# A change to a kernel

A Trainium2 kernel in Tile. Each change is traced through the code before it is run; then its result is given, and at the end why.

## The inputs

From the reference program:

~~~python
D_MODEL = 2048
BATCH = 1
SEQ = 256
DEPTH = 1
N_MIXERS = 4
MEM_LEN = 256
RMS_EPS = 1e-6
NEG = -1e30
BIG = 1e30
SSD_EXPAND = 2
SSD_D_INNER = SSD_EXPAND * D_MODEL
SSD_HEAD_DIM = 64
SSD_N_HEADS = SSD_D_INNER // SSD_HEAD_DIM
SSD_N_GROUPS = 8
SSD_HPG = SSD_N_HEADS // SSD_N_GROUPS
SSD_D_STATE = 128
SSD_CONV = 4
SSD_CHUNK = 128
SSD_CONV_DIM = SSD_D_INNER + 2 * SSD_N_GROUPS * SSD_D_STATE
SSD_IN_DIM = SSD_D_INNER + SSD_CONV_DIM + SSD_N_HEADS
NSA_HEAD_DIM = 128
NSA_N_HEADS = D_MODEL // NSA_HEAD_DIM
NSA_KV_GROUPS = 4
NSA_HPG = NSA_N_HEADS // NSA_KV_GROUPS
NSA_KV_DIM = NSA_KV_GROUPS * NSA_HEAD_DIM
NSA_CMP_BLOCK = 32
NSA_CMP_STRIDE = 16
NSA_CMP_HIDDEN = 256
NSA_SLC_BLOCK = 64
NSA_TOPK = 16
NSA_N_LOCAL = 2
NSA_WINDOW = 512
NSA_Q_BLOCK = 64
NSA_WIN_Q_BLOCK = 128
NSA_IN_DIM = NSA_N_HEADS * NSA_HEAD_DIM + 6 * NSA_KV_DIM + 3 * NSA_N_HEADS
SGU_CHUNK = 128
SGU_WIDTH = 2 * D_MODEL
SGU_GROUPS = 8
SGU_GROUP_DIM = SGU_WIDTH // SGU_GROUPS
XA_HEADS = 4
def setup_inputs(seed=0):
    out = dict(first_inputs(seed))
    for name, value in second_inputs(seed + 1).items():
        if name != "x":
            out[name + "_2"] = value
    return out
def setup_inputs(seed=0):
    import zlib
    import numpy as np
    out = dict(_drawn_inputs(seed))
    spreads = {}
    factors = {'ffn_conv_b': 3.42,
     'kv_norm_g_2': 8.0,
     'fgate_b_2': 64.0,
     'norm1_g_2': 5.354,
     'norm2_g_2': 8.0,
     'conv_b_2': 8.0,
     'final_g_2': 7.958}
    for name, (base, spread) in spreads.items():
        noise = np.random.default_rng([zlib.crc32(name.encode()), seed]).standard_normal(out[name].shape)
        drawn = base * np.exp(spread * noise) if base else spread * noise
        out[name] = __import__('jax').numpy.asarray(drawn.astype(out[name].dtype))
    for name, factor in factors.items():
        out[name] = (out[name] * factor).astype(out[name].dtype)
    return out
~~~

## The kernel

This version passes the check below. Parts that the changes do not touch are left out, as marked.

~~~python
import math
from contextlib import ExitStack
import concourse.bass as bass
import concourse.tile as tile
from concourse import mybir
from concourse._compat import with_exitstack
F32 = mybir.dt.float32
F32R = mybir.dt.float32r
I32 = mybir.dt.int32
AF = mybir.ActivationFunctionType
ALU = mybir.AluOpType
AX = mybir.AxisListType
PSUM = bass.MemoryType.PSUM
P = 128
T = 256
D = 2048
KD = D // P
SLAB = 1024
BPS = SLAB // P
EPS = 1e-6
NEG = -1e30
SSD_INNER = 4096
SSD_G = 8
SSD_H = 64
SSD_DIN = SSD_INNER + 2 * 1024
FFN_H = 5632
NF = FFN_H // P
N_BUCKETS = 32
MAX_DISTANCE = 128
def _cols(c0, n=P):
    return [(c0, n, 0)]
def outer(kt, n):
    return [(k, j) for k in range(kt) for j in range(n)]
def staggered(ks, n, tail=4):
    head, last = ks[: len(ks) - tail], ks[len(ks) - tail :]
    return [(k, j) for k in head for j in range(n)] + [(k, j) for j in range(n) for k in last]
OUT = (range(0, 5), range(5, 11), range(11, 16))
MIX_ORDER = [8, 9, 10, 11] + list(range(8)) + [12, 13, 14, 15]
def make_plan():
    plan = []
    def add(name, src, chunks, order):
        plan.append((name, src, chunks, order))
    def add_out(pre, src, ks, tail):
        for i, r in enumerate(OUT):
            add(f"{pre}{i}", src, [_cols(c * P) for c in r], staggered(ks, len(r), tail))
# ... lines 46 to 52 left out
        parts = [(f"z{g}_{j}", (4 * g + j) * P) for j in range(4)]
# ... lines 54 to 60 left out
    add_out("xo", "xa_w_o", list(range(4)), 0)
    def ffn(pre, up, down):
        add(f"{pre}up0", up, [_cols(0), _cols(FFN_H), _cols(P), _cols(FFN_H + P)], outer(KD, 4))
        for c in range(2, NF):
            add(f"{pre}g{c}", up, [_cols(c * P)], outer(KD, 1))
            add(f"{pre}v{c}", up, [_cols(FFN_H + c * P)], outer(KD, 1))
        add_out(f"{pre}dn", down, list(range(NF)), 4)
# ... lines 68 to 81 left out
    for i in MIX_ORDER:
        if i >= 8:
            add(f"bk{i - 8}", "w_in_2", [_cols(bk + (i - 8) * P)], outer(KD, 1))
            add(f"bq{i - 8}", "w_in_2", [_cols(bq + (i - 8) * P)], outer(KD, 1))
        else:
            add(f"aq{i}", "w_in_2", [_cols(aq + i * P)], outer(KD, 1))
    add_out("wo", "w_o_2", MIX_ORDER, 4)
    ffn("s", "w_up_2", "w_down_2")
    return plan
PLAN = make_plan()
NBLK = sum(len(g[3]) for g in PLAN)
NSLAB = -(-NBLK // BPS)
PCOLS = {}
_n = 0
for _name, _w in (
    [(k, KD) for k in ("gpre0", "gpre1", "gpre2", "gpost0", "gpost1", "gpost2", "gmem",
                       "n1", "n2", "fin")]
    + [("scw", 4 * 48), ("scb", 48), ("sD", 32), ("sng", 32),
       ("fcw", 3 * 88), ("fcb", 88), ("gcw", 3 * 88), ("gcb", 88), ("kvg", 2), ("fgb", 8)]
):
    PCOLS[_name] = (_n, _w)
    _n += _w
NPAR = _n
@with_exitstack
def net(ctx: ExitStack, tc: tile.TileContext, A: dict, out: bass.AP):
    nc = tc.nc
    V, S, G, TE = nc.vector, nc.scalar, nc.gpsimd, nc.tensor
    per = ctx.enter_context(tc.tile_pool(name="per", bufs=1, side="left"))
    dram = ctx.enter_context(tc.tile_pool(name="dram", bufs=1, space=bass.MemoryType.DRAM))
    psum = ctx.enter_context(tc.tile_pool(name="psum", bufs=1, space=PSUM))
    banks = {}
    def psum_banks(acc):
        banks.update(acc=list(range(acc)), sm=list(range(acc, 8)))
    def bank(kind):
        b = banks[kind].pop(0)
        banks[kind].append(b)
        return psum.tile([P, 512], F32, tag=f"b{b}", name=kind, bufs=1)
    def acc_ps():
        return bank("acc")
    def sm_ps():
        return bank("sm")
    psum_banks(5)
    cst = per.tile([P, 4, P], F32, tag="cst", name="cst")
    par = per.tile([P, NPAR], F32, tag="par", name="par")
    ident, upper, later, causal = (cst[:, i, :] for i in range(4))
    ones = per.tile([P, P], F32, tag="ones", name="ones")
    def pc(name, i, rows=slice(0, P)):
        c0, w = PCOLS[name]
        assert i < w
        return par[rows, c0 + i : c0 + i + 1]
    raws, slabs = [], []
    LOADS, splits = 4, [4]
    ahead = {}
    pos = [0]
    gi = [0]
    def next_block(n=1):
# ... lines 138 to 141 left out
        while len(raws) <= min(s + LOADS, NSLAB - 1):
            i = len(raws)
            raws.append(per.tile([P, SLAB], F32, tag="raw", name=f"raw{i}", bufs=5))
            if i in ahead:
                ahead[i]()
            step = SLAB // 2 if i == 0 else SLAB
            for c in range(0, SLAB, step):
                nc.sync.dma_start(raws[i][:, c : c + step], A["w"][i][:, c : c + step])
        while len(slabs) <= min(s + splits[0], NSLAB - 1):
            i = len(slabs)
            sp = per.tile([P, 2, SLAB], F32R, tag="split", name=f"sp{i}", bufs=5)
            step = SLAB // 2 if i == 0 else SLAB
            for c in range(0, SLAB, step):
                sl = slice(c, c + step)
                S.activation(sp[:, 0, sl], raws[i][:, sl], AF.Copy)
                V.tensor_tensor(sp[:, 1, sl], raws[i][:, sl], sp[:, 0, sl], op=ALU.subtract)
            slabs.append(sp)
        sp = slabs[s]
        return sp[:, 0, o * P : (o + n) * P], sp[:, 1, o * P : (o + n) * P]
    waiting = []
    def after(n, fn):
        waiting.append((pos[0] + n, fn))
    def due():
        while waiting and waiting[0][0] <= pos[0]:
            waiting.pop(0)[1]()
    def take(name):
        g = PLAN[gi[0]]
        assert g[0] == name, (g[0], name)
        gi[0] += 1
        return len(g[2]), g[3]
    def proj(name, act, evac, mid=None, each=None, wide=True, early=0):
        n, order = take(name)
        ps, left, started = {}, {}, set()
        for k, j in order:
            left[j] = left.get(j, 0) + 1
        last = {j: left[j] for j in left}
        done, seen = [], set()
        rows = list(dict.fromkeys(k for k, _ in order))
        for k, j in order:
            i = rows.index(k)
            for r in rows[i : i + 1 + early] if early else ():
                act(r)
            hi, lo = next_block()
            a = act(k)
            if each is not None and k not in seen:
                each(k)
            seen.add(k)
            if j not in ps:
                ps[j] = acc_ps()
            first = left[j] == last[j]
            left[j] -= 1
            if wide:
                TE.matmul(ps[j], hi, a.rearrange("p a t -> p (a t)"), start=first, stop=False)
            else:
                for c in range(2):
                    TE.matmul(ps[j][:, :T], hi, a[:, c], start=first and c == 0, stop=False)
            TE.matmul(ps[j][:, :T], lo, a[:, 0], start=False, stop=left[j] == 0)
            due()
            if left[j] == 0:
                if mid is None:
                    evac(j, ps[j])
                else:
                    done.append(j)
        if mid is not None:
            mid()
            for j in done:
                evac(j, ps[j])
    def total(ps, rows=None, dst=None):
        b = per.tile([P, T], F32, tag="tb", name="tb", bufs=3)
        S.activation(b, ps[:, T:], AF.Copy)
        if dst is None:
            dst = per.tile([P, T], F32, tag="ts", name="ts", bufs=3)
        V.tensor_tensor(dst, ps[:, :T], b, op=ALU.add)
        if rows is not None:
            V.tensor_tensor(dst, dst, rows, op=ALU.mult)
        return dst
    def times(ps, rows):
        dst = per.tile([P, T], F32, tag="ts", name="ts", bufs=3)
        V.tensor_tensor(dst, ps[:, :T], rows, op=ALU.mult)
        return dst
    def proj_tm(name, act, evac):
        n, order = take(name)
        kt = order[-1][0] + 1
        ps = [acc_ps(), acc_ps()]
        for k in range(kt):
            hi, lo = next_block(4)
            a = act(k)
            for t in range(2):
                sl = slice(t * P, (t + 1) * P)
                TE.matmul(ps[t], a[:, 0, sl], hi, start=k == 0, stop=False)
                TE.matmul(ps[t], a[:, 0, sl], lo, start=False, stop=False)
                TE.matmul(ps[t], a[:, 1, sl], hi, start=False, stop=k == kt - 1)
            due()
        for t in range(2):
            evac(t, ps[t])
    def keep_warm(n, lhs, rhs):
        p = sm_ps()
        for _ in range(n):
            TE.matmul(p[:, : rhs.shape[-1]], lhs, rhs, start=True, stop=True)
    def row(name, bufs=3):
        return per.tile([P, T], F32, tag="row", name=name, bufs=bufs)
    def rstd_ps(sq, dim, eps, name, warm=(0, 0)):
        ps = sm_ps()
        for i, q in enumerate(sq):
            for t in range(2):
                TE.matmul(ps[:, t : t + 1], q[:, t * P : (t + 1) * P], ones[:, 0:1],
                          start=i == 0 and t == 0, stop=i == len(sq) - 1 and t == 1)
        if warm[0]:
            keep_warm(warm[0], ones, sq[-1][:, :P])
        def c2(n):
            return per.tile([P, 2], F32, tag=n, name=f"{name}_{n}", bufs=2)
        v, hv, y, t = c2("r_v"), c2("r_hv"), c2("r_y"), c2("r_t")
        V.tensor_scalar(v, ps[:, 0:2], 1.0 / dim, eps, op0=ALU.mult, op1=ALU.add)
        V.tensor_scalar(y.bitcast(I32), v.bitcast(I32), -0.5, float(0x5F3759DF),
                        op0=ALU.mult, op1=ALU.add)
        V.tensor_scalar(hv, v, -0.5, None, op0=ALU.mult)
        for _ in range(3):
            for i in range(2):
                c = slice(i, i + 1)
                V.scalar_tensor_tensor(t[:, c], y[:, c], hv[:, c], y[:, c],
                                       op0=ALU.mult, op1=ALU.mult)
            V.scalar_tensor_tensor(y, t, 1.5, y, op0=ALU.add, op1=ALU.mult)
        p2 = sm_ps()
        for i in range(2):
            TE.transpose(p2[:, i * P : (i + 1) * P], y[:, i : i + 1].broadcast_to([P, P]), ident)
        if warm[1]:
            keep_warm(warm[1], y[:, 0:1].broadcast_to([P, P]), ones)
        return y, p2[:, :T]
    def rstd(sq, dim, eps, name):
        y, ps = rstd_ps(sq, dim, eps, name)
        return y, to_row(ps, name)
    def to_row(ps, name):
        r = row(f"{name}_row")
        S.activation(r, ps, AF.Copy)
        return r
    def split(dst, src, gain=None):
        if gain is None:
            S.activation(dst[:, 0], src, AF.Copy)
            V.tensor_tensor(dst[:, 1], src, dst[:, 0], op=ALU.subtract)
        else:
            S.activation(dst[:, 0], src, AF.Copy, scale=gain)
            V.scalar_tensor_tensor(dst[:, 1], src, gain, dst[:, 0], op0=ALU.mult, op1=ALU.subtract)
    def htile(name):
        return per.tile([P, 2, T], F32R, tag="h", name=name, bufs=16)
    def fly(name):
        return per.tile([P, 2, T], F32R, tag="fly", name=name, bufs=6)
    class Squares:
        def __init__(self, name, n, alone=2):
            self.n, self.alone, self.i = n, alone, 0
            self.acc = [per.tile([P, T], F32, tag="sqa", name=f"{name}{c}", bufs=3)
                        for c in range(2)]
            self.tiles = list(self.acc) if n > 2 else []
        def add(self, src):
            i = self.i
            self.i += 1
            if i < 2 and self.n > 2:
                S.activation(self.acc[i], src, AF.Square)
                return
            q = per.tile([P, T], F32, tag="sq", name="sq", bufs=3)
            S.activation(q, src, AF.Square)
            if i >= self.n - self.alone:
                self.tiles.append(q)
            else:
                a = self.acc[i % 2]
                V.tensor_tensor(a, a, q, op=ALU.add)
        def rstd(self, *args):
            return rstd(self.sums(), *args)
        def sums(self):
            assert self.i == self.n
            return self.tiles
    def parts(tiles):
        return lambda k: tiles[k]
    def onfly(src, gain=None):
        have = {}
        def act(k):
            if k not in have:
                have[k] = fly(f"fly{k}")
                split(have[k], src(k), None if gain is None else gain(k))
            return have[k]
        return act
    yg_stack, ssd_stack = ExitStack(), ExitStack()
    sp = ssd_stack.enter_context(
        tc.tile_pool(name="ssd", bufs=1, side="left", reuse_waits="tile"))
    dta = sp.tile([P, 2, SSD_H], F32, tag="dta", name="dta")
    xin_stack = ExitStack()
    xin = xin_stack.enter_context(tc.tile_pool(name="xin", bufs=1, side="right"))
    x0 = [xin.tile([P, 2, T], F32, tag=f"x{i}", name=f"x{i}") for i in range(8)]
    assert PCOLS["gpre0"][0] == 0
    nc.sync.dma_start(par[:, :KD], A["par"][:, :KD])
    for i in range(8):
        ahead[i] = lambda i=i: nc.sync.dma_start(x0[i], A["x"][:, 2 * i : 2 * i + 2, :])
    V.memset(ones, 1.0)
    keep_warm(12, ones, ones)
    warm = per.tile([P, 1], F32, tag="warm", name="warm")
    S.activation(warm, ones[:, :1], AF.Tanh)
    ahead[8] = lambda: nc.sync.dma_start(cst, A["cst"])
    ahead[9] = lambda: nc.sync.dma_start(par[:, KD:], A["par"][:, KD:])
    ahead[10] = lambda: nc.sync.dma_start(dta, A["dta"])
    xh, st, s0 = [], {}, {}
    def x_part(k):
        if k == len(xh):
            xh.append(htile(f"xh{k}"))
            split(xh[k], x0[k // 2][:, k % 2, :], pc("gpre0", k))
        return xh[k]
    def x_norm():
        s = Squares("x0", KD)
        for k in range(KD):
            s.add(x0[k // 2][:, k % 2, :])
        st["col"], st["row"] = s.rstd(D, EPS, "x0")
    proj("s0", x_part, lambda j, ps: s0.update({j: ps}), mid=x_norm, wide=False)
    xin_stack.close()
    c0, _ = PCOLS["scw"]
    half = per.tile([P, 1], F32, tag="half", name="half")
# ... lines 355 to 357 left out
    def conv4_silu(dst, ps, c, narrow=True):
        u = (times if narrow else total)(ps, xrow)
        a = sp.tile([P, T], F32, tag="cv", name="cv", bufs=3)
        S.activation(a, u, AF.Identity, scale=pc("scw", 3 * 48 + c), bias=pc("scb", c))
        for sh in (1, 2, 3):
            V.scalar_tensor_tensor(a[:, sh:], u[:, : T - sh], pc("scw", (3 - sh) * 48 + c),
                                   a[:, sh:], op0=ALU.mult, op1=ALU.add)
        th = sp.tile([P, T], F32, tag="th", name="th", bufs=2)
        S.activation(th, a, AF.Tanh)
        V.scalar_tensor_tensor(dst, th, 1.0, a, op0=ALU.add, op1=ALU.mult)
    def z_gate(dst, ps, narrow=True):
        u = (times if narrow else total)(ps, xrow)
        th = sp.tile([P, T], F32, tag="th", name="thz", bufs=2)
        S.activation(th, u, AF.Tanh, scale=0.5)
        V.scalar_tensor_tensor(dst, th, 1.0, u, op0=ALU.add, op1=ALU.mult)
    def softplus(dst, x, tmp, sign):
        ab, e, r, s2, q = tmp
        V.tensor_scalar(ab, x, -1.0, None, op0=ALU.mult)
# ... lines 376 to 386 left out
        V.tensor_tensor(dst, ab, q, op=ALU.add)
    dtm = sp.tile([P, 2, SSD_H], F32, tag="dtm", name="dtm")
    acs = sp.tile([P, 2, SSD_H], F32, tag="acs", name="acs")
    dte = sp.tile([P, SSD_H], F32, tag="dte", name="dte")
    csd = dram.tile([SSD_H, T], F32, name="csd")
    eat = sp.tile([P, SSD_H], F32, tag="eat", name="eat")
    def steps(raw):
        n = SSD_H
        w = sp.tile([P, 8, 2, n], F32, tag="R", name="w", bufs=2)
# ... lines 396 to 400 left out
            V.scalar_tensor_tensor(y[:, c], p[:, c * n : (c + 1) * n], st["col"][:, c : c + 1],
                                   dta[:, 0], op0=ALU.mult, op1=ALU.add)
        softplus(dtm, y, [w[:, c] for c in range(5)], 1.0)
        S.activation(dta[:, 1], dta[:, 1], AF.Exp)
        atm = sp.tile([P, 2, n], F32, tag="atm", name="atm")
# ... lines 406 to 408 left out
    def decays(atm):
        n = SSD_H
        cs = sp.tile([n, T], F32, tag="R", name="cs", bufs=2)
# ... lines 412 to 423 left out
    def group_tiles(g):
        return (sp.tile([P, T], F32, tag="Bm", name=f"Bm{g}", bufs=2),
                sp.tile([P, T], F32, tag="Cm", name=f"Cm{g}", bufs=2),
                sp.tile([P, 4, T], F32, tag="xs", name=f"xs{g}", bufs=2))
    xrow = sp.tile([P, T], F32, tag="xrow", name="xrow")
    V.tensor_copy(xrow, st["row"])
    tiles0 = Bm, Cm, xs = group_tiles(0)
    dt_raw = sp.tile([SSD_H, T], F32, tag="dtr", name="dtr")
# ... lines 432 to 439 left out
    ygp = yg_stack.enter_context(
        tc.tile_pool(name="ygp", bufs=1, side="right", reuse_waits="tile"))
    yg = [ygp.tile([P, 4, T], F32, tag=f"yg{g}", name=f"yg{g}") for g in range(SSD_G)]
    ysq = Squares("ysq", 32)
    for g in range(SSD_G):
# ... lines 445 to 458 left out
        cb = sp.tile([P, 2, P], F32, tag="cb", name="cb", bufs=1)
        V.tensor_tensor(cb, p[:, :T].rearrange("p (c l) -> p c l", c=2),
                        upper.unsqueeze(1).broadcast_to([P, 2, P]), op=ALU.mult)
        M = []
        for c in range(2):
            m = sp.tile([P, 8, P], F32, tag="R", name=f"R{g}_{c}", bufs=2)
# ... lines 465 to 474 left out
        for c in range(2):
# ... lines 476 to 478 left out
            xd = sp.tile([P, 8, 64], F32, tag="xdt", name="xdt", bufs=3)
# ... lines 480 to 485 left out
        Bt = sp.tile([P, P], F32, tag="Bt", name="Bt", bufs=1)
        S.activation(Bt, p[:, :P], AF.Copy)
        xde = sp.tile([P, 8, 64], F32, tag="xde", name="xde", bufs=1)
# ... lines 489 to 493 left out
        prev = sp.tile([P, 512], F32, tag="prev", name="prev", bufs=1)
        S.activation(prev, p, AF.Copy)
        yt = []
        for c in range(2):
# ... lines 498 to 501 left out
            y = sp.tile([P, 512], F32, tag="yt", name="yt", bufs=3)
# ... lines 503 to 507 left out
            if c == 0:
                p = sm_ps()
                TE.matmul(p, Cm[:, P:], prev, start=True, stop=True)
                yo = sp.tile([P, 8, 64], F32, tag="yo", name="yo", bufs=1)
# ... lines 512 to 514 left out
        for i in range(2):
            p = sm_ps()
            for j in (2 * i, 2 * i + 1):
                for c in range(2):
                    o = (j % 2) * T + c * P
                    TE.transpose(p[:, o : o + P], yt[c][:, j * P : (j + 1) * P], ident)
            for j in (2 * i, 2 * i + 1):
                t = sp.tile([P, T], F32, tag="cv", name="yx", bufs=3)
                V.scalar_tensor_tensor(t, xs[:, j, :], pc("sD", 4 * g + j),
                                       p[:, (j % 2) * T : (j % 2 + 1) * T],
                                       op0=ALU.mult, op1=ALU.add)
# ... lines 526 to 528 left out
    xp = ctx.enter_context(tc.tile_pool(name="xp", bufs=1, side="left", reuse_waits="tile"))
    X = [xp.tile([P, 4, T], F32, tag=f"X{i}", name=f"X{i}") for i in range(4)]
    def m4tile(name):
        return xp.tile([P, 4, T], F32, tag="m", name=name, bufs=4)
    def of4(tiles, k):
        return tiles[k // 4][:, k % 4, :]
    memr = [m4tile(f"mem{i}") for i in range(4)]
    for i in range(4):
        G.dma_start(memr[i], A["mem"][:, 4 * i : 4 * i + 4, :])
    for i in range(4):
        G.dma_start(X[i], A["x"][:, 4 * i : 4 * i + 4, :])
    _, yrow = ysq.rstd(SSD_INNER, 4 * EPS, "yn")
    mh, mst = [], {}
    msq = Squares("msq", KD)
    def memory(k):
        h = htile(f"mh{k}")
        split(h, of4(memr, k), pc("gmem", k))
        mh.append(h)
        msq.add(of4(memr, k))
        if k == KD - 1:
            mst["col"], mst["row"] = msq.rstd(D, EPS, "mem")
    def sublayer_out(pre, act, rows, gpost, side=None, wide=True):
        m = {}
        s = Squares(pre + "sq", KD)
        for i, r in enumerate(OUT):
            def ev(j, ps):
                k = r[j]
                if k // 4 not in m:
                    m[k // 4] = m4tile(f"{pre}m{k}")
                t = total(ps, rows) if wide else ps[:, :T]
                s.add(t)
                S.activation(of4(m, k), t, AF.Copy, scale=pc(gpost, k))
            if side is not None and i == 1:
                psum_banks(6)
            if i == 2:
                splits[0] = 3
            each = None
            if side is not None and i == 0:
                def each(k):
                    if k >= 8 and k % 2 == 0 and (k - 8) // 2 < KD - 4:
                        side((k - 8) // 2)
            if side is not None and i == 1:
                def each(k):
                    if k < 4:
                        side(KD - 4 + k)
            proj(f"{pre}{i}", act(), ev, each=each, wide=wide, early=2)
        return m, s
    def residual(m, s, gpre, name, tile_of, warm=(0, 0)):
        _, r_ps = rstd_ps(s.sums(), D, EPS, name + "r", warm)
        hs, r_sb = [], []
        def upto(k):
            while len(hs) <= k:
                a = len(hs)
                b = a + (1 if a < 2 else 2)
                x, mm = (t[a // 4][:, a % 4 : a % 4 + b - a, :] for t in (X, m))
                r = r_sb[0] if r_sb else r_ps
                V.tensor_tensor(mm, mm, r.unsqueeze(1).broadcast_to([P, b - a, T]), op=ALU.mult)
                V.tensor_tensor(x, x, mm, op=ALU.add)
                if a == 1:
                    r_sb.append(to_row(r_ps, name + "r"))
                for i in range(a, b):
                    h = tile_of(f"{name}{i}")
                    split(h, of4(X, i), pc(gpre, i))
                    hs.append(h)
            return hs[k]
        return upto
    def x_stats(name, st):
        def mid():
            s = Squares(f"{name}sq", KD)
            for k in range(KD):
                s.add(of4(X, k))
            st["col"], st["row"] = s.rstd(D, EPS, name)
        return mid
    m, osq = sublayer_out(
        "so", lambda: onfly(lambda k: of4(yg, k), lambda k: pc("sng", k)), yrow, "gpost0", memory)
    yg_stack.close()
    xa_stack = ExitStack()
    ap = xa_stack.enter_context(
        tc.tile_pool(name="xa", bufs=1, side="right", reuse_waits="tile"))
    hs = residual(m, osq, "gpre1", "ha",
                  lambda n: ap.tile([P, 2, T], F32R, tag="ha", name=n, bufs=16))
    kt = m4tile("xkt")
    vt = m4tile("xvt").rearrange("p (t c) m -> p t (c m)", t=2)
    proj("xk", parts(mh), lambda j, ps: total(ps, mst["row"], kt[:, j, :]), each=lambda k: hs(max(0, k - 2)))
    st = {}
    qx = {}
    def ev(j, ps):
        qx[j] = total(ps, st["row"], ap.tile([P, T], F32, tag="q", name=f"q{j}", bufs=4))
    proj("xq", hs, ev, mid=x_stats("xa", st), early=2)
    scale = P ** -0.5
    oh, pts = [], []
    for h in range(4):
        p = sm_ps()
        for t in range(2):
            TE.matmul(p[:, t * T : (t + 1) * T], qx[h][:, t * P : (t + 1) * P], kt[:, h, :],
                      start=True, stop=True)
        mx = ap.tile([P, 2], F32, tag="mx", name="mx", bufs=2)
        V.tensor_reduce(out=mx, in_=p.rearrange("p (t m) -> p t m", t=2), axis=AX.X, op=ALU.max)
        V.tensor_scalar(mx, mx, -scale, None, op0=ALU.mult)
        e = ap.tile([P, 2, T], F32, tag="e", name="e", bufs=2)
        sm = ap.tile([P, 2], F32, tag="smm", name="smm", bufs=2)
        for t in range(2):
            S.activation(e[:, t, :], p[:, t * T : (t + 1) * T], AF.Exp, bias=mx[:, t : t + 1],
                         scale=scale, accum_out=sm[:, t : t + 1])
        V.reciprocal(sm, sm)
        for t in range(2):
            V.tensor_scalar(e[:, t, :], e[:, t, :], sm[:, t : t + 1], None, op0=ALU.mult)
        p = sm_ps()
        for mt in range(2):
            for t in range(2):
                TE.transpose(p[:, mt * T + t * P : mt * T + (t + 1) * P],
                             e[:, t, mt * P : (mt + 1) * P], ident)
        pt = ap.tile([P, 2, T], F32, tag="pt", name="pt", bufs=4)
        S.activation(pt.rearrange("p a b -> p (a b)"), p, AF.Copy)
        pts.append(pt)
    proj_tm("xv", parts(mh),
            lambda t, ps: S.activation(vt[:, t, :], ps, AF.Copy, scale=mst["col"][:, t : t + 1]))
    for h in range(4):
        p = sm_ps()
        for mt in range(2):
            TE.matmul(p[:, :T], vt[:, mt, h * P : (h + 1) * P], pts[h][:, mt, :],
                      start=mt == 0, stop=mt == 1)
        f = fly(f"xo{h}")
        split(f, p[:, :T])
        oh.append(f)
    m, osq = sublayer_out("xo", lambda: parts(oh), None, "gpost1", wide=False)
    xa_stack.close()
    def ffn(pre, hs, cw, cb, side=None):
        stack = ExitStack()
        hp = stack.enter_context(
            tc.tile_pool(name=pre + "hp", bufs=1, side="right", reuse_waits="tile"))
        hid = {}
        st = {}
        gate = {}
        def conv3(ps, c):
            u = total(ps, st["row"])
            a = hp.tile([P, T], F32, tag="a", name="a", bufs=3)
            S.activation(a, u, AF.Identity, scale=pc(cw, 2 * 88 + c), bias=pc(cb, c))
            for sh in (1, 2):
                V.scalar_tensor_tensor(a[:, sh:], u[:, : T - sh], pc(cw, (2 - sh) * 88 + c),
                                       a[:, sh:], op0=ALU.mult, op1=ALU.add)
            return a
        def ev_gate(c, ps):
            a = conv3(ps, c)
            gate[c] = hp.tile([P, T], F32, tag="gt", name="gt", bufs=2)
            S.activation(gate[c], a, AF.Silu)
        def ev_val(c, ps):
            a = conv3(ps, NF + c)
            hid[c] = hp.tile([P, T], F32, tag=f"hid{c}", name=f"hid{c}")
            V.tensor_tensor(hid[c], gate[c], a, op=ALU.mult)
        proj(f"{pre}up0", hs, lambda j, ps: (ev_val if j % 2 else ev_gate)(j // 2, ps),
             mid=x_stats(pre, st), early=2)
        if side is not None:
            side()
        for c in range(2, NF):
            proj(f"{pre}g{c}", hs, lambda _, ps: ev_gate(c, ps))
            proj(f"{pre}v{c}", hs, lambda _, ps: ev_val(c, ps))
        return stack, hid
    bd2 = dram.tile([8, P, 384], F32, name="bd2")
    def position_bias():
        t5 = fly("t5").bitcast(F32).rearrange("p a t -> p (a t)")
        G.dma_start(t5[:N_BUCKETS, :392], A["t5"])
        p = sm_ps()
        TE.matmul(p[:8, :384], t5[:N_BUCKETS, 384:392], t5[:N_BUCKETS, :384], start=True, stop=True)
        bvec = fly("bvec").bitcast(F32).rearrange("p a t -> p (a t)")[:8, :384]
        S.activation(bvec, p[:8, :384], AF.Copy)
        bd = dram.tile([8, 384], F32, name="bd")
        G.dma_start(bd, bvec)
        G.dma_start(bd2, bass.AP(tensor=bd.tensor, offset=bd[0:1].offset,
                                 ap=[[384, 8], [0, P], [1, 384]]))
    hs = residual(m, osq, "gpre2", "hf", htile, (10, 8))
    fstack, hid = ffn("f", hs, "fcw", "fcb", position_bias)
    m, osq = sublayer_out("fdn", lambda: onfly(lambda k: hid[k]), None, "gpost2")
    fstack.close()
    hs = residual(m, osq, "n1", "hm", htile, (10, 8))
    psum_banks(5)
    mx_stack = ExitStack()
    mp = mx_stack.enter_context(
        tc.tile_pool(name="mix", bufs=1, side="right", reuse_waits="tile"))
    st = {}
    cm = mp.tile([P, 384], F32, tag="cm", name="cm")
    V.memset(cm[:, P:T], 0.0)
    V.tensor_copy(cm[:, :P], causal)
    V.tensor_copy(cm[:, T:], causal)
    HALF = ((0, P), (P, 384))
    cd = dram.tile([8, T], F32, name="cd")
    cum = mp.tile([P, 2, 8], F32, tag="cum", name="cum")
    kidx = mp.tile([P, T], F32, tag="kidx", name="kidx")
    wtm = mp.tile([P, 2, P], F32, tag="wtm", name="wtm")
    sel = mp.tile([P, 384], F32, tag="sel", name="sel")
    V.tensor_copy(sel, cm)
    def idx_scores(i, ps):
        q = total(ps, st["row"])
        def scores():
            for hh in range(2):
                h = 2 * i + hh
                r = slice(hh * 64, hh * 64 + 64)
                p = sm_ps()
                TE.matmul(p[:, :P], q[r, :P], kidx[r, :P], start=True, stop=True)
                TE.matmul(p[:, P:384], q[r, P:], kidx[r, :], start=True, stop=True)
                rl = mp.tile([P, 384], F32, tag="rl", name="rl", bufs=2)
                S.activation(rl, p[:, :384], AF.Relu, scale=0.125)
                for t, (a, b) in enumerate(HALF):
                    V.scalar_tensor_tensor(sel[:, a:b], rl[:, a:b], wtm[:, t, 64 + h : 65 + h],
                                           sel[:, a:b], op0=ALU.mult, op1=ALU.add)
        after(8, scores)
    craw, ckv = {}, {}
    def latents(j, ps):
        craw[j] = total(ps, st["row"], mp.tile([P, T], F32, tag="craw", name="craw", bufs=2))
        if j == 1:
            s = Squares("csq", 2)
            for k in range(2):
                s.add(craw[k])
            _, crow = s.rstd(256, EPS, "ckv")
            for k in range(2):
                V.scalar_tensor_tensor(craw[k], craw[k], pc("kvg", k), crow,
                                       op0=ALU.mult, op1=ALU.mult)
                ckv[k] = fly(f"ckv{k}")
                split(ckv[k], craw[k])
    def misc(ps):
        ms = total(ps, st["row"], mp.tile([P, T], F32, tag="rl", name="ms", bufs=2))
        V.tensor_copy(kidx[:64], ms[:64])
        S.dma_start(kidx[64:], ms[:64])
        p = sm_ps()
        for t in range(2):
            TE.transpose(p[:, t * P : (t + 1) * P], ms[:, t * P : (t + 1) * P], ident)
        S.activation(wtm.rearrange("p a b -> p (a b)"), p[:, :T], AF.Copy)
        V.tensor_scalar(wtm[:, :, 64:80], wtm[:, :, 64:80], 0.25, None, op0=ALU.mult)
        y = mp.tile([P, 2, 8], F32, tag="fy", name="fy")
        c0, _ = PCOLS["fgb"]
        V.tensor_tensor(y, wtm[:, :, 96:104],
                        par[:, c0 : c0 + 8].unsqueeze(1).broadcast_to([P, 2, 8]), op=ALU.add)
        lf = mp.tile([P, 2, 8], F32, tag="lf", name="lf")
        tmp = mp.tile([P, 5, 2, 8], F32, tag="lgt", name="lgt")
        softplus(lf, y, [tmp[:, c] for c in range(5)], -1.0)
        V.tensor_scalar(lf, lf, -1.0, None, op0=ALU.mult)
        p = sm_ps()
        TE.matmul(p[:, :8], upper, lf[:, 0, :], start=True, stop=True)
        TE.matmul(p[:, 8:16], ones, lf[:, 0, :], start=True, stop=False)
        TE.matmul(p[:, 8:16], upper, lf[:, 1, :], start=False, stop=True)
        V.tensor_copy(cum.rearrange("p a b -> p (a b)"), p[:, :16])
        p = sm_ps()
        TE.matmul(p[:8, :P], lf[:, 0, :], upper, start=True, stop=True)
        TE.matmul(p[:8, P:T], lf[:, 0, :], ones, start=True, stop=False)
        TE.matmul(p[:8, P:T], lf[:, 1, :], upper, start=False, stop=True)
        cums = mp.tile([8, T], F32, tag="rl", name="cums", bufs=2)
        V.tensor_copy(cums, p[:8, :T])
        G.dma_start(cd, cums)
    def ev(j, ps):
        if j < 2:
            latents(j, ps)
        elif j == 2:
            misc(ps)
        else:
            idx_scores(0, ps)
    proj("kv", hs, ev, mid=x_stats("mx", st), early=2)
    for c in range(1, 8):
        proj(f"iq{c}", hs, lambda _, ps: idx_scores(c, ps))
    tbias = []
    for i in range(4):
        tbias.append(per.tile([P, 2, T], F32, tag="fly", name=f"tbias{i}", bufs=6))
        G.dma_start(tbias[i], bass.AP(tensor=bd2.tensor,
                                      offset=bd2[0:1].offset + 2 * i * P * 384 + P - 1,
                                      ap=[[383, P], [P * 384, 2], [1, T]]))
    vb = mp.tile([P, 2, 1024], F32, tag="vb", name="vb")
    for c in range(2):
        proj_tm(f"bv{c}", hs,
                lambda t, ps: S.activation(vb[:, t, c * 512 : (c + 1) * 512], ps, AF.Copy,
                                           scale=st["col"][:, t : t + 1]))
    m8 = mp.tile([P, 2, 8], F32, tag="m8", name="m8")
    for _ in range(8):
# ... lines 800 to 805 left out
    ka = mp.tile([P, 8, T], F32, tag="ka", name="ka")
    va = mp.tile([P, 2, 1024], F32, tag="va", name="va")
# ... lines 808 to 813 left out
    def attend(i, ps, k, v, bias, op):
        q = total(ps, st["row"])
        lt = [None]
        def scores():
            p = sm_ps()
            TE.matmul(p[:, :P], q[:, :P], k[:, :P], start=True, stop=True)
            TE.matmul(p[:, P:384], q[:, P:], k, start=True, stop=True)
            l = lt[0] = mp.tile([P, 384], F32, tag="lg", name="lg", bufs=2)
            V.scalar_tensor_tensor(l, p[:, :384], scale, bias, op0=ALU.mult, op1=op)
            mx = mp.tile([P, 2], F32, tag="mxx", name="mxx", bufs=2)
            sm = mp.tile([P, 2], F32, tag="smx", name="smx", bufs=2)
            for t, (a, b) in enumerate(HALF):
                V.tensor_reduce(out=mx[:, t : t + 1], in_=l[:, a:b], axis=AX.X, op=ALU.max)
            V.tensor_scalar(mx, mx, -1.0, None, op0=ALU.mult)
            for t, (a, b) in enumerate(HALF):
                S.activation(l[:, a:b], l[:, a:b], AF.Exp, bias=mx[:, t : t + 1],
                             accum_out=sm[:, t : t + 1])
            V.reciprocal(sm, sm)
            for t, (a, b) in enumerate(HALF):
                V.tensor_scalar(l[:, a:b], l[:, a:b], sm[:, t : t + 1], None, op0=ALU.mult)
            after(15, result)
        def result():
# ... lines 836 to 839 left out
            pt = mp.tile([P, 384], F32, tag="ptx", name="ptx", bufs=2)
# ... lines 841 to 848 left out
    for i in MIX_ORDER:
        h = i % 8
        vs = slice(h * P, (h + 1) * P)
        bias = mp.tile([P, 384], F32, tag="bias", name="bias", bufs=3)
        if i >= 8:
            cb = mp.tile([P, T], F32, tag="cumb", name="cumb", bufs=2)
# ... lines 855 to 859 left out
            kb = mp.tile([P, T], F32, tag="kb", name="kb", bufs=2)
            proj(f"bk{h}", hs, lambda _, ps: total(ps, st["row"], kb))
            proj(f"bq{h}", hs,
                 lambda _, ps: attend(i, ps, kb, vb[:, :, vs], bias, ALU.subtract))
        else:
            for t, (a, b) in enumerate(HALF):
                V.tensor_tensor(bias[:, a:b], tbias[h // 2][:, h % 2, P - t * P :],
                                sel[:, a:b], op=ALU.add)
            proj(f"aq{h}", hs,
                 lambda _, ps: attend(i, ps, ka[:, h, :], va[:, :, vs], bias, ALU.add))
    hs = []
    for i, r in enumerate(OUT):
        def ev(j, ps):
            k = r[j]
            V.tensor_tensor(of4(X, k), of4(X, k), total(ps), op=ALU.add)
            h = htile(f"h2_{k}")
            split(h, of4(X, k), pc("n2", k))
            hs.append(h)
        if i == 1:
            psum_banks(6)
        proj(f"wo{i}", onfly(lambda k: of4(mix, k)), ev, early=2)
    mx_stack.close()
    fstack, hid = ffn("s", parts(hs), "gcw", "gcb")
    s = Squares("fin", KD)
    o = {}
    for i, r in enumerate(OUT):
        def ev(j, ps):
            k = r[j]
            V.tensor_tensor(of4(X, k), of4(X, k), total(ps), op=ALU.add)
            s.add(of4(X, k))
            if k // 4 not in o:
                o[k // 4] = m4tile(f"o{k // 4}")
            S.activation(of4(o, k), of4(X, k), AF.Copy, scale=pc("fin", k))
        proj(f"sdn{i}", onfly(lambda k: hid[k]), ev, early=2)
    _, frow = s.rstd(D, EPS, "fin")
    for i in range(8):
        t = o[i // 2][:, i % 2 * 2 : i % 2 * 2 + 2, :]
        V.tensor_tensor(t, t, frow.unsqueeze(1).broadcast_to([P, 2, T]), op=ALU.mult)
        (nc.sync if i % 2 else S).dma_start(out[:, 2 * i : 2 * i + 2, :], t)
    fstack.close()
    assert gi[0] == len(PLAN)
def _pack_weights(np, src):
    w = np.zeros((NSLAB, P, SLAB), np.float32)
    b = 0
    for _, name, chunks, order in PLAN:
        m = src[name]
        for k, j in order:
            s, o = divmod(b, BPS)
            for c0, n, d0 in chunks[j]:
                w[s, :, o * P + d0 : o * P + d0 + n] = m[k * P : (k + 1) * P, c0 : c0 + n]
            b += 1
    return w
def _cm(np, v):
    v = np.asarray(v)
    return v.reshape(-1, v.shape[-1] // P, P).transpose(2, 0, 1).reshape(P, -1)
def _bucket(np):
    n = np.arange(256)
    exact = N_BUCKETS // 2
    nf = np.maximum(n, 1).astype(np.float32)
    large = exact + (np.log(nf / exact) / math.log(MAX_DISTANCE / exact)
                     * (N_BUCKETS - exact)).astype(np.int32)
    return np.where(n < exact, n, np.minimum(large, N_BUCKETS - 1))
def _arrays(np, i):
# ... lines 923 to 941 left out
    for name, (c0, w) in PCOLS.items():
        if name == "fgb":
            v = np.broadcast_to(f["fgate_b_2"][0], (P, 8))
        else:
            v = _cm(np, cols[name])
        par[:, c0 : c0 + w] = v
# ... lines 948 to 956 left out
    def tok(a):
        return np.ascontiguousarray(a[0].T.reshape(KD, P, T).transpose(1, 0, 2))
    return {
        "w": _pack_weights(np, src),
# ... lines 961 to 964 left out
        "mem": tok(f["mem"]),
        "t5": np.concatenate([onehot, f["t5_table_2"]], 1),
    }
def kernel(**inputs):
    import numpy as np
    import concourse.bacc as bacc
    from concourse.bass_utils import run_bass_kernel_spmd
    arrays = _arrays(np, inputs)
    nc = bacc.Bacc("TRN2", target_bir_lowering=False, num_devices=1)
    aps = {
        k: nc.dram_tensor(k, v.shape, mybir.dt.from_np(v.dtype), kind="ExternalInput").ap()
        for k, v in arrays.items()
    }
    out = nc.dram_tensor("out", (P, KD, T), F32, kind="ExternalOutput").ap()
    with tile.TileContext(nc) as tc:
        net(tc, aps, out)
    r = run_bass_kernel_spmd(nc, [arrays], core_ids=[0])
    o = np.asarray(r.results[0]["out"])
    return np.ascontiguousarray(o.transpose(1, 0, 2).reshape(D, T).T)[None]
~~~

## The check

Each version is built for the chip and then run in the instruction-level simulator with its race detector on. The run must end, and the outputs must be finite and agree with the reference within bounds. A version can fail by a data race, a semaphore race, a deadlock, NaN or inf, wrong values, a read of memory that it has not written, or a refusal by the build. The simulator fills memory that was never written with NaN and refuses most reads of bytes that still belong to an earlier tile. Tile gives a tile its slot at its first write; tiles of one tag take their slots in the order in which the code first writes them, while other ready work may be reordered; a deadlock over slots is found when the kernel is built.

## Change 1, to the kernel above

~~~diff
--- before.py
+++ after.py
@@ -162,16 +162,16 @@
     def after(n, fn):
         waiting.append((pos[0] + n, fn))
     def due():
-        while waiting and waiting[0][0] <= pos[0]:
-            waiting.pop(0)[1]()
+        while any(w[0] <= pos[0] for w in waiting):
+            waiting.pop(min(range(len(waiting)), key=lambda i: waiting[i][0]))[1]()
     def take(name):
         g = PLAN[gi[0]]
         assert g[0] == name, (g[0], name)
         gi[0] += 1
         return len(g[2]), g[3]
-    def proj(name, act, evac, mid=None, each=None, wide=True, early=0):
+    def proj(name, act, evac, mid=None, each=None, wide=True, early=0, delay=0):
         n, order = take(name)
-        ps, left, started = {}, {}, set()
+        ps, left = {}, {}
         for k, j in order:
             left[j] = left.get(j, 0) + 1
         last = {j: left[j] for j in left}
@@ -203,9 +203,15 @@
                 else:
                     done.append(j)
         if mid is not None:
-            mid()
-            for j in done:
-                evac(j, ps[j])
+            finish = mid()
+            def rest():
+                finish()
+                for j in done:
+                    evac(j, ps[j])
+            if delay:
+                after(delay, rest)
+            else:
+                rest()
     def total(ps, rows=None, dst=None):
         b = per.tile([P, T], F32, tag="tb", name="tb", bufs=3)
         S.activation(b, ps[:, T:], AF.Copy)
@@ -347,7 +353,9 @@
         s = Squares("x0", KD)
         for k in range(KD):
             s.add(x0[k // 2][:, k % 2, :])
-        st["col"], st["row"] = s.rstd(D, EPS, "x0")
+        def finish():
+            st["col"], st["row"] = s.rstd(D, EPS, "x0")
+        return finish
     proj("s0", x_part, lambda j, ps: s0.update({j: ps}), mid=x_norm, wide=False)
     xin_stack.close()
     c0, _ = PCOLS["scw"]
@@ -548,8 +556,12 @@
         if k == KD - 1:
             mst["col"], mst["row"] = msq.rstd(D, EPS, "mem")
     def sublayer_out(pre, act, rows, gpost, side=None, wide=True):
-        m = {}
+        m, gained = {}, []
         s = Squares(pre + "sq", KD)
+        def gain():
+            while gained:
+                dst, t, g = gained.pop(0)
+                S.activation(dst, t, AF.Copy, scale=g)
         for i, r in enumerate(OUT):
             def ev(j, ps):
                 k = r[j]
@@ -557,7 +569,9 @@
                     m[k // 4] = m4tile(f"{pre}m{k}")
                 t = total(ps, rows) if wide else ps[:, :T]
                 s.add(t)
-                S.activation(of4(m, k), t, AF.Copy, scale=pc(gpost, k))
+                gained.append((of4(m, k), t, pc(gpost, k)))
+                if i < 2:
+                    gain()
             if side is not None and i == 1:
                 psum_banks(6)
             if i == 2:
@@ -572,9 +586,10 @@
                     if k < 4:
                         side(KD - 4 + k)
             proj(f"{pre}{i}", act(), ev, each=each, wide=wide, early=2)
-        return m, s
-    def residual(m, s, gpre, name, tile_of, warm=(0, 0)):
+        return m, s, gain
+    def residual(m, s, gain, gpre, name, tile_of, warm=(0, 0)):
         _, r_ps = rstd_ps(s.sums(), D, EPS, name + "r", warm)
+        gain()
         hs, r_sb = [], []
         def upto(k):
             while len(hs) <= k:
@@ -597,27 +612,26 @@
             s = Squares(f"{name}sq", KD)
             for k in range(KD):
                 s.add(of4(X, k))
-            st["col"], st["row"] = s.rstd(D, EPS, name)
+            def finish():
+                st["col"], st["row"] = s.rstd(D, EPS, name)
+            return finish
         return mid
-    m, osq = sublayer_out(
+    m, osq, gain = sublayer_out(
         "so", lambda: onfly(lambda k: of4(yg, k), lambda k: pc("sng", k)), yrow, "gpost0", memory)
     yg_stack.close()
     xa_stack = ExitStack()
     ap = xa_stack.enter_context(
         tc.tile_pool(name="xa", bufs=1, side="right", reuse_waits="tile"))
-    hs = residual(m, osq, "gpre1", "ha",
+    hs = residual(m, osq, gain, "gpre1", "ha",
                   lambda n: ap.tile([P, 2, T], F32R, tag="ha", name=n, bufs=16))
     kt = m4tile("xkt")
     vt = m4tile("xvt").rearrange("p (t c) m -> p t (c m)", t=2)
     proj("xk", parts(mh), lambda j, ps: total(ps, mst["row"], kt[:, j, :]), each=lambda k: hs(max(0, k - 2)))
     st = {}
     qx = {}
-    def ev(j, ps):
-        qx[j] = total(ps, st["row"], ap.tile([P, T], F32, tag="q", name=f"q{j}", bufs=4))
-    proj("xq", hs, ev, mid=x_stats("xa", st), early=2)
     scale = P ** -0.5
-    oh, pts = [], []
-    for h in range(4):
+    oh, pts = [], {}
+    def scores(h):
         p = sm_ps()
         for t in range(2):
             TE.matmul(p[:, t * T : (t + 1) * T], qx[h][:, t * P : (t + 1) * P], kt[:, h, :],
@@ -633,6 +647,8 @@
         V.reciprocal(sm, sm)
         for t in range(2):
             V.tensor_scalar(e[:, t, :], e[:, t, :], sm[:, t : t + 1], None, op0=ALU.mult)
+        after(16, lambda: transposed(h, e))
+    def transposed(h, e):
         p = sm_ps()
         for mt in range(2):
             for t in range(2):
@@ -640,9 +656,14 @@
                              e[:, t, mt * P : (mt + 1) * P], ident)
         pt = ap.tile([P, 2, T], F32, tag="pt", name="pt", bufs=4)
         S.activation(pt.rearrange("p a b -> p (a b)"), p, AF.Copy)
-        pts.append(pt)
+        pts[h] = pt
+    def ev(j, ps):
+        qx[j] = total(ps, st["row"], ap.tile([P, T], F32, tag="q", name=f"q{j}", bufs=4))
+        after(8 + 4 * j, lambda: scores(j))
+    proj("xq", hs, ev, mid=x_stats("xa", st), early=2, delay=8)
     proj_tm("xv", parts(mh),
             lambda t, ps: S.activation(vt[:, t, :], ps, AF.Copy, scale=mst["col"][:, t : t + 1]))
+    assert not waiting
     for h in range(4):
         p = sm_ps()
         for mt in range(2):
@@ -651,7 +672,7 @@
         f = fly(f"xo{h}")
         split(f, p[:, :T])
         oh.append(f)
-    m, osq = sublayer_out("xo", lambda: parts(oh), None, "gpost1", wide=False)
+    m, osq, gain = sublayer_out("xo", lambda: parts(oh), None, "gpost1", wide=False)
     xa_stack.close()
     def ffn(pre, hs, cw, cb, side=None):
         stack = ExitStack()
@@ -677,7 +698,7 @@
             hid[c] = hp.tile([P, T], F32, tag=f"hid{c}", name=f"hid{c}")
             V.tensor_tensor(hid[c], gate[c], a, op=ALU.mult)
         proj(f"{pre}up0", hs, lambda j, ps: (ev_val if j % 2 else ev_gate)(j // 2, ps),
-             mid=x_stats(pre, st), early=2)
+             mid=x_stats(pre, st), early=2, delay=8)
         if side is not None:
             side()
         for c in range(2, NF):
@@ -696,11 +717,11 @@
         G.dma_start(bd, bvec)
         G.dma_start(bd2, bass.AP(tensor=bd.tensor, offset=bd[0:1].offset,
                                  ap=[[384, 8], [0, P], [1, 384]]))
-    hs = residual(m, osq, "gpre2", "hf", htile, (10, 8))
+    hs = residual(m, osq, gain, "gpre2", "hf", htile, (10, 8))
     fstack, hid = ffn("f", hs, "fcw", "fcb", position_bias)
-    m, osq = sublayer_out("fdn", lambda: onfly(lambda k: hid[k]), None, "gpost2")
+    m, osq, gain = sublayer_out("fdn", lambda: onfly(lambda k: hid[k]), None, "gpost2")
     fstack.close()
-    hs = residual(m, osq, "n1", "hm", htile, (10, 8))
+    hs = residual(m, osq, gain, "n1", "hm", htile, (10, 8))
     psum_banks(5)
     mx_stack = ExitStack()
     mp = mx_stack.enter_context(
@@ -781,7 +802,7 @@
             misc(ps)
         else:
             idx_scores(0, ps)
-    proj("kv", hs, ev, mid=x_stats("mx", st), early=2)
+    proj("kv", hs, ev, mid=x_stats("mx", st), early=2, delay=8)
     for c in range(1, 8):
         proj(f"iq{c}", hs, lambda _, ps: idx_scores(c, ps))
     tbias = []
~~~

### Trace

**Step 1. The hunks in order.**
- `due()` pops the item with the smallest target instead of the head. `proj` gains `delay`, and `mid()` now returns `finish`. `rest` runs `finish` and the evacuations, either at once or `delay` blocks later.
- `x_norm` returns `finish`.
- `sublayer_out` queues its gain activations in `gained`. They run at once for `i < 2` and are otherwise left for `residual`. This touches tags `ts` (3 slots), `m` (4) and, for `wide=False`, the acc banks.
- `residual` takes `gain` and calls it after `rstd_ps`.
- `x_stats` returns `finish`. Tags: `sqa`, `sq`, `row`, `r_v`, `r_hv`, `r_y`, `r_t`, and the sm banks.
- The four-head attention loop becomes `scores(h)` and `transposed(h, e)`, run through `after` during `xv`. Tags: `e` (2), `mx`, `smm` (2), `pt` (4), `q` (4), and the sm banks.
- `delay=8` is set on `xq`, `up0` and `kv`. `assert not waiting` is added before the output heads.

**Step 2. Does every `mid` return a callable?** `x_norm` and `x_stats` both return `finish`, and they are the only two passed as `mid`. `x_norm` has `delay=0`, so `st` is filled before `xrow` copies `st["row"]`. The removed `started` set has no reader in `proj`. This closes.

**Step 3. Do the delayed accumulators collide with the next projection?** After `psum_banks(6)`, acc is 0..5. "so1" takes six banks and "so2" takes 0-4. `xk` takes 5,0,1,2 and `xq` takes 3,4,5,0. `xv` takes 1,2. The four banks waiting for `rest` are disjoint from the two of `xv`. For `up0`, four are held and `g2` takes a fifth. For `kv` under `psum_banks(5)`, banks 0-3 are held and `iq1` takes 4. `rest` runs at the eighth block of the following projection, before another bank is requested. This closes by count.

**Step 4. Does the delayed `finish` lose its squares?** `sums()` holds two `sqa` and two `sq` tiles. Between `mid()` and `finish()` come only `xv`, `position_bias` with part of `g2`, or part of `iq1`. None writes a `Squares` tile. `latents` does, but `rest` calls `finish()` before `evac`. This closes.

**Step 5. Do the deferred gains deadlock over `ts`?** In "so2" the totals are t0..t4 (k = 11..15) in three slots. t3 needs t0's slot, which waits for the deferred `S.activation(dst, t, AF.Copy, scale=g)`. That activation needs only t0, `par` and m[2], which k = 8..10 already wrote, so it is ready work and may move ahead. t4 waits for the gain of k = 12. That gain first-writes m[3], whose slot was mem3's, last read by `memory(15)` in "so1". Nothing there depends on t3 or t4, so no cycle forms. "fdn" has the same shape, with the earlier m tiles consumed by the "hf" residual. For "xo", t is a bank. Five of six banks are held, and `gain()` precedes the next `acc_ps`. This closes.

**Step 6. Does the new order in `due` harm `attend`?** A result is due 15 blocks after its own scores. The next head's scores are due at least 16 blocks after those. The smallest target therefore gives the old order. The `after` arguments captured by `ev(j, ps)` and `scores(h)` are parameters or locals of that call, so no late binding occurs.

**Step 7. Schedule of the xa callbacks.** Let the end of `xq` be position 0. The update of `pos` lies in the left-out lines of `next_block`. `next_block(4)` hands over four blocks, so 4 per call is taken, giving 64 positions in `xv`.
- k=1, position 8: `rest` runs, `qx[0..3]` are written, and `after(8 + 4 * j, ...)` queues scores at 16, 20, 24, 28.
- `scores(0)` at 16 queues `transposed(0)` at 32. The others go to 36, 40, 44.

Every item is done by 44, so `assert not waiting` holds. The code order is s0, s1, s2, s3, t0, t1, t2, t3. Even ignoring the exact increment, s2 targets 24 and t0 targets 32, so s2 precedes t0.

**Step 8. Do two `e` slots carry four heads?** `e = ap.tile([P, 2, T], F32, tag="e", name="e", bufs=2)` is written by the Exp in `scores` and last read by `TE.transpose(..., e[:, t, ...], ident)` in `transposed`. Previously that read came in the same iteration. Now e0 and e1 fill both slots, and e2's first write, the Exp of s2, waits for e0's release. That release waits for t0's transposes. Can t0 be moved ahead of s2's Exp, as the gains were in Step 5? That depends on its destination.

**Step 9. The bank under `transposed(0)`.** sm is [6, 7], and each bank is a tag with `bufs=1`. No other `sm_ps` call lies between s0 and t3, since `proj_tm` itself takes only acc banks. Call the bank of s0 X and the other Y:
- s0: X, s1: Y, s2: X, s3: Y, t0: X, t1: Y.

Tag X is first written in the order s0, s2, t0. So t0's first transpose needs the release of s2's `p`. The readers of that `p` are `V.tensor_reduce` and `S.activation(e[:, t, :], p[:, t * T : (t + 1) * T], AF.Exp, ...)`, the very Exp that first-writes e2.

**Step 10. The chain closed.** The Exp of s2 needs e0's slot. e0's release needs t0's transposes. t0's transposes need bank X from s2's `p`. That release needs the Exp of s2. This is a ring with no outside exit. Could t0 pass s2 in tag X? No, because tiles of one tag are first written in code order. Could e2 use another slot? e1's is held until t1, which takes bank Y after s3's `p`. s3's `p` is itself held by the Exp into e3. Reordering ready work does not help, since none of the four is ready.

**Step 11. Remaining places.** `q` has four slots for four tiles, and `pt` has four as well. `mx` and `smm` are last read inside `scores`. `kt` is written in `xk` before s0, and `vt` is written at the end of `xv`. All operands keep legal engines: TensorE writes PSUM, and ScalarE and VectorE read it, as the Trainium skill's PSUM page allows. No other fault appears.

**Step 12. Weighing.** The ring of Step 10 is independent of timing and is met when slots are assigned, before any simulation. The forecast is a deadlock over slots, found at the build, between tag `e` and the two sm banks.

Verdict before the run: it deadlocks (chance of passing: 4 in 100).

### Result

The version deadlocked.

~~~text
DeadlockException: Deadlock detected!
Tile e_8717 (needed by I-8719, InstActivation from kernel.py::645) is waiting for a slot of tag 'e' (without tag= or offset=, a tile's tag is its name) of pool 'xa' (bufs=2); all of that tag's slots are held by e_8674, e_8698.
Tile sm_8754 (needed by I-8755, InstMatmult from kernel.py::655) is waiting for a slot of tag 'b6' of pool 'psum' (bufs=1); all of that tag's slots are held by sm_8711.
Tile sm_8772 (needed by I-8773, InstMatmult from kernel.py::655) is waiting for a slot of tag 'b7' of pool 'psum' (bufs=1); all of that tag's slots are held by sm_8735.
Tile sp255_8946 (needed by I-8947, InstActivation from kernel.py::156) is waiting for a slot of tag 'split' of pool 'per' (bufs=5); all of that tag's slots are held by sp250_8794, sp251_8818, sp252_8835, sp253_8880, sp254_8914.
Tile raw260_9110 (needed by I-9111, InstDMACopy from kernel.py::149) is waiting for a slot of tag 'raw' of pool 'per' (bufs=5); all of that tag's slots are held by raw255_8912, raw256_8944, raw257_8992, raw258_9023, raw259_9060.
If the tiles on a line above must be live at the same time, raise bufs= for their tag or give some of them another tag.
  line 1000, in kernel: with tile.TileContext(nc) as tc:
~~~

## Trying a fix

Steps 8 to 10 found this ring: e_8717 is e2, sm_8711 is the scores(2) bank in b6, and sm_8754 is transposed(0). The sp255 and raw260 lines are downstream. The repair must place each transposed(j) before scores(j + 2); new targets do so without more space.

~~~diff
--- before.py
+++ after.py
@@ -648,5 +648,5 @@
         for t in range(2):
             V.tensor_scalar(e[:, t, :], e[:, t, :], sm[:, t : t + 1], None, op0=ALU.mult)
-        after(16, lambda: transposed(h, e))
+        after(12, lambda: transposed(h, e))
     def transposed(h, e):
         p = sm_ps()
@@ -660,5 +660,5 @@
     def ev(j, ps):
         qx[j] = total(ps, st["row"], ap.tile([P, T], F32, tag="q", name=f"q{j}", bufs=4))
-        after(8 + 4 * j, lambda: scores(j))
+        after(8 + 8 * j, lambda: scores(j))
     proj("xq", hs, ev, mid=x_stats("xa", st), early=2, delay=8)
     proj_tm("xv", parts(mh),
~~~

From the end of xq, scores fall at 16, 24, 32, 40 and transposes at 28, 36, 44, 52, likely within xv's 64 blocks. The order s0, s1, t0, s2, t1, s3, t2, t3 frees each e slot before reuse and has no ties; the sm banks alternate without a ring. No space is added. The remaining risk is a fault hidden later, in the delayed up0 or kv evacuations or fdn's deferred gains; their counts close. Chance of passing: 88 in 100.

The patched version passed the check.

The run confirms that the ring over `e` is gone and that `assert not waiting` holds; the patched version was not run on a chip. The patch cures the fault and gives up 4 of the 16 blocks between scores and transposes. "The repair must place each transposed(j) before scores(j + 2)" is too strong: four `e` slots would also break the ring, given the space for them. The 64-block count rests on left-out lines; neither hunk ran alone.

## Why change 1 failed

The deciding rule is that tiles of one tag are first written in code order, so a reader cannot overtake an earlier first write in its bank's tag. It comes from the statement of Tile under "The check". Before the change, each head's transposes stood in the same iteration as its scores, ahead of the next head's first write to `e`.

On a chip. The build stops while the instructions are being ordered, so no program exists and nothing reaches a chip.

The trace in hindsight. Steps 8 to 10 decided it. Step 7 took the advance of `pos` from left-out lines of `next_block`. The order s2 before t0 does not need it, since the targets are 24 against at least 32.

Steps 3 and 5 weighed the held accumulators and `ts` under deferred gains. The patched version keeps both as the change wrote them, and it builds and passes, so their conclusions hold in the check. It also keeps the new `due`, which supports Step 6, whose argument rested in part on left-out lines of `attend`.

To carry over. When a loop body is split into delayed callbacks, write out the order in which they will run and count, per tag, how many tiles are written before the callback that last reads the first one. Include the single-slot PSUM banks that producer and reader rotate through.
